# A change to a kernel

A Trainium2 kernel in Tile. Each change is traced through the code before it is run; then its result is given, and at the end why.

## The inputs

From the reference program:

~~~python
D_MODEL = 1024
BATCH = 1
SEQ = 256
DEPTH = 4
CHUNK = 64
Q_BLOCK = 128
N_MIXERS = 3
MLA_HEADS = 16
QK_NOPE = 64
QK_ROPE = 32
V_HEAD = 64
Q_LORA = 384
KV_LORA = 256
ROPE_THETA = 10000.0
CONV_WIDTH = 31
POOL_WINDOWS = (2, 4, 8, 16)
POOL_GROUPS = len(POOL_WINDOWS)
D_FF = 4 * D_MODEL
NORM_EPS = 1e-6
NEG_INF = -1e30
kernel_name = "hybrid_mla_conformer_pool_trunk"
_first_inputs = setup_inputs
_narrow_inputs = setup_inputs
~~~

The reference program's inputs, by name, type and shape:

~~~text
x: float32 [1, 256, 1024]
c: float32 [1, 1024]
positions: int32 [1, 256]
ada_w: float32 [4, 1024, 6144]
ada_b: float32 [4, 6144]
norm_g: float32 [4, 4, 1024]
mla_w_dq: float32 [2, 1024, 384]
mla_q_norm_g: float32 [2, 384]
mla_w_uq: float32 [2, 384, 1536]
mla_w_dkv: float32 [2, 1024, 288]
mla_kv_norm_g: float32 [2, 256]
mla_w_ukv: float32 [2, 256, 2048]
mla_w_o: float32 [2, 1024, 1024]
conv_w_pw1: float32 [1, 1024, 2048]
conv_b_pw1: float32 [1, 2048]
conv_w_dw: float32 [1, 31, 1024]
conv_b_dw: float32 [1, 1024]
conv_ln_g: float32 [1, 1024]
conv_ln_b: float32 [1, 1024]
conv_w_pw2: float32 [1, 1024, 1024]
conv_b_pw2: float32 [1, 1024]
pool_w: float32 [1, 4, 256, 256]
pool_b: float32 [1, 4, 256]
pool_scale: float32 [1, 1024]
ffn_w1: float32 [4, 1024, 4096]
ffn_w2: float32 [4, 4096, 1024]
~~~

## The kernel

This version passes the check below. Parts that the changes do not touch are left out, as marked.

~~~python
import math
from contextlib import ExitStack
import numpy as np
import concourse.bass as bass
import concourse.tile as tile
from concourse import mybir
from concourse.masks import make_identity
from concourse._compat import with_exitstack
F32 = mybir.dt.float32
F32R = mybir.dt.float32r
I32 = mybir.dt.int32
BF16 = mybir.dt.bfloat16
AF = mybir.ActivationFunctionType
ALU = mybir.AluOpType
AX = mybir.AxisListType
PSUM = bass.MemoryType.PSUM
P = 128
D = 1024
S = 256
NT = S // P
KT = D // P
DEPTH = 4
HEADS = 16
NOPE = 64
ROPE = 32
VH = 64
QL = 384
KVL = 256
QKD = NOPE + ROPE
CHUNK = 64
CW = 31
EPS = 1e-6
NEG = -1e30
HG = 4
NG = HEADS // HG
NFC = 16
SCALE = 1.0 / math.sqrt(QKD)
NRAW = 5
NADA = 4
NHL = 6
MV = (2, 4, 6)
LATE = 1
GFREE = 2
CF = 14
@with_exitstack
def tile_trunk(ctx: ExitStack, tc: tile.TileContext, x, cT, pos, invf, ada_w, ada_bg,
# ... lines 47 to 50 left out
    V = nc.vector
    A = nc.scalar
    G = nc.gpsimd
    T = nc.tensor
    cp = ctx.enter_context(tc.tile_pool(name="cp", bufs=1))
    raws = ctx.enter_context(tc.tile_pool(name="raws", bufs=NRAW))
    araws = ctx.enter_context(tc.tile_pool(name="araws", bufs=NADA))
    his = ctx.enter_context(tc.tile_pool(name="his", bufs=NHL))
    los = ctx.enter_context(tc.tile_pool(name="los", bufs=NHL))
    act = ctx.enter_context(tc.tile_pool(name="act", bufs=1))
    tmp = ctx.enter_context(tc.tile_pool(name="tmp", bufs=2))
    sm = ctx.enter_context(tc.tile_pool(name="sm", bufs=4))
    ps = ctx.enter_context(tc.tile_pool(name="ps", bufs=1, space=PSUM))
    dr = ctx.enter_context(tc.tile_pool(name="dr", bufs=3, space=bass.MemoryType.DRAM))
    def bank(tag, name):
        return ps.tile([P, 512], F32, tag=tag, name=name, bufs={"y": 4, "h": 3, "ada": 1}[tag])
    ctx.enter_context(tc.manual_schedule(engines={mybir.EngineType.SP}))
    ct_in = cp.tile([P, KT], F32, name="ct_in")
    nc.sync.dma_start(ct_in, cT)
    cp.tile([P, 16], F32, name="align_c")
    xs = cp.tile([P, NT, D], F32, name="xs")
    pos_sb = cp.tile([P, NT], I32, name="pos_sb")
    bg = cp.tile([P, 2, 512], F32, name="bg")
    G.memset(bg, 0.0)
    ident = cp.tile([P, P], F32, name="ident")
    make_identity(nc, ident)
    mhalf = cp.tile([P, 1], F32, name="mhalf")
    G.memset(mhalf, -0.5)
    ones_c = cp.tile([P, 32], F32, name="ones_c")
    G.memset(ones_c, 1.0)
    ones_f = cp.tile([P, P], F32, name="ones_f")
    G.memset(ones_f, 1.0)
    pick = cp.tile([40, 8], F32R, name="pick")
# ... lines 84 to 86 left out
    sh_cols = cp.tile([P, 40], F32, name="sh_cols")
    G.memset(sh_cols, 0.0)
    ones_r = cp.tile([1, P], F32R, name="ones_r")
    V.tensor_copy(ones_r, ones_f[0:1])
    c_act = cp.tile([P, KT, 32], F32, name="c_act")
    A.activation(c_act, ct_in.unsqueeze(2).to_broadcast([P, KT, 32]), AF.Silu)
    sm.tile([P, 40], F32, tag="align_s", name="align_s", bufs=1)
    HALF = (slice(0, 512), slice(512, 1024))
    def rsqrt_eps(*ms, eng=None):
        v = sm.tile([P, 1], F32, tag="v", name="v")
        if len(ms) == 1:
            G.tensor_scalar(v, ms[0], EPS, None, ALU.add)
        elif eng is V:
            line("dve", V.tensor_scalar(v, ms[0], ms[1], EPS, ALU.add, ALU.add))
        else:
            G.tensor_scalar(v, ms[0], ms[1], EPS, ALU.add, ALU.add)
        r = sm.tile([P, 1], F32, tag="r", name="r")
        gate["pow"] = G.tensor_tensor(r, v, mhalf, op=ALU.pow)
        return r
    last = {}
    def line(eng, ins):
        if eng in last:
            nosync(ins, last[eng])
        last[eng] = ins
        return ins
    def sq(src, n, acc):
        junk = tmp.tile([P, 512], BF16, tag="junk", name="junk", bufs=1)
        return A.activation(junk[:, :src.shape[-1]], src, AF.Square, scale=1.0 / math.sqrt(n),
                            accum_out=acc)
    gate = {"act": None, "dve": None, "pool": None, "pe": None, "free": 0}
    def nosync(ins, behind):
        tc.add_manual_dep(ins.ins, behind.ins.name,
                          mybir.DependencyInfo(mybir.DependencyClass.NoSync,
                                               mybir.DependencyReason.DATA),
                          reason="after the chain")
    def after(ins, eng):
        if gate[eng] is not None and -12 < gate["free"] <= 0:
            nosync(ins, gate[eng])
    fetched = {}
    def fetch(src):
        raw = raws.tile([P, D], F32, tag="raw", name="raw")[0:src.shape[0], 0:src.shape[1]]
        nc.sync.dma_start(raw, src)
        fetched[(src.tensor.name, src.offset)] = raw
    loaded = {}
    def load(src, pre=None, lined=False):
        key = (src.tensor.name, src.offset)
        if key in loaded:
            return loaded.pop(key)
        o = (slice(0, src.shape[0]), slice(0, src.shape[1]))
        if key not in fetched:
            fetch(src)
        raw = fetched.pop(key)
        if pre is not None:
            pre(raw)
        h = his.tile([P, D], F32R, tag="hi", name="hi")[o]
        l = los.tile([P, D], F32R, tag="lo", name="lo")[o]
        put = (lambda ins, eng: line(eng, ins)) if lined else after
        put(A.copy(h, raw), "act")
        put(V.tensor_tensor(l, raw, h.bitcast(F32), op=ALU.subtract), "dve")
        gate["free"] -= 1
        return h, l
    rows = {}
# ... lines 149 to 154 left out
    def ada_fetch(n):
        for _ in range(n):
            if nfetched[0] == len(todo):
                return
            i, g, k = todo[nfetched[0]]
            nfetched[0] += 1
            raw = araws.tile([P, 2048], F32, tag="araw", name="araw")
            nc.sync.dma_start(raw, ada_w[i, g, k])
            units.append((i, g, k, raw))
            if k == 5:
                nc.sync.dma_start(bg[0:P:32], ada_bg[i, g])
    ALL = range(KT)
    def ada(n, vec=()):
        for _ in range(n):
            if not units:
                ada_fetch(1)
            if not units:
                return
            i, g, k, raw = units.pop(0)
            if k == 0:
                grp.clear()
            if k in vec:
                ck = c_act[:, k, 0:1]
                first = "acc" not in grp
                if first:
                    grp["acc"] = sum_tiles()
                for h, acc in enumerate(grp["acc"]):
                    sl = slice(D * h, D * h + D)
                    if first:
                        V.tensor_scalar(acc, raw[:, sl], ck, None, ALU.mult)
                    else:
                        V.scalar_tensor_tensor(acc, raw[:, sl], ck, acc,
                                               op0=ALU.mult, op1=ALU.add)
            else:
                ada_mm(c_act[:, k, :], [raw[:, D * h:D * h + D] for h in range(2)],
                       k == KT - 1 and "acc" not in grp)
            if k == KT - 1:
                ada_flush(True)
                if defer[0] is None:
                    ada_row(i, g, grp["pt"])
                else:
                    defer[0].append((i, g, grp["pt"]))
    defer = [None]
    def ada_row(i, g, pt, put=lambda eng, ins: ins):
        row = act.tile([P, 512], F32, tag=f"row{g}", name=f"row{g}", bufs=2 if g == 1 else 1)
        put("dve", V.tensor_tensor(row, pt, bg[:, 0], op=ALU.add))
        if g == 1:
            put("dve", V.tensor_tensor(row, row, bg[:, 1], op=ALU.mult))
        else:
            put("dve", V.scalar_tensor_tensor(row[64:], row[64:], 1.0, bg[64:, 1],
                                              op0=ALU.add, op1=ALU.mult))
        rows[(i, g)] = row
    def sum_tiles():
        if scope[0] is None:
            return [tmp.tile([P, D], F32, tag="xa", name="acc") for _ in range(2)]
        t = scope[0].tile([P, 2 * D], F32, tag="acc", name="acc", bufs=1)
        return [t[:, 0:D], t[:, D:]]
    def ada_flush(stop=False):
        if "acc" in grp:
            ada_mm(ones_c, grp.pop("acc"), stop)
    def ada_mm(lhsT, raw, stop):
        first = "pt" not in grp
        if first:
            grp["pt"] = bank("ada", "adap")
        for j in range(4):
            mm = T.matmul(grp["pt"][32 * j:32 * j + 32, :], lhsT, raw[j // 2][:, HALF[j % 2]],
                          start=first, stop=stop)
            if gate["pe"] is not None:
                nosync(mm, gate["pe"])
        gate["ada"] = mm
    def first_unit(q, u, pt):
        raw = araws.tile([P, 2048], F32, tag="araw", name="araw")
        nc.sync.dma_start(raw, ada_w[0, 0, 2 * q + u])
        for k in range(4):
            T.matmul(pt[32 * k:32 * k + 32, :], c_act[:, 4 * u + k, :],
                     raw[:, 512 * k:512 * k + 512], start=(u == 0), stop=(u == 1))
    def first_cols(q, pt):
        row = tmp.tile([P, 512], F32, tag="v", name="row", bufs=3)
        V.tensor_copy(row, pt)
        b = bank("h", "cols")
        for n in range(4):
            gate["pe"] = T.matmul(b[:, n:n + 1], row[:, n * P:(n + 1) * P], sel,
                                  start=(n == 0), stop=(n == 3), skip_group_check=True)
        c4 = sm.tile([P, 4], F32, tag="c4", name="c4", bufs=2)
        V.tensor_tensor(c4, b[:, 0:4], bias4[:, q], op=ALU.add)
        V.tensor_tensor(c4[:, 2:4], c4[:, 2:4], gain4[:, q], op=ALU.mult)
        return c4
    bias4 = cp.tile([P, 4, 4], F32, name="bias4")
    gain4 = cp.tile([P, 4, 2], F32, name="gain4")
    sel = cp.tile([P, 1], F32, name="sel")
    def first_bias():
        V.tensor_reduce(sel, ident[:, 0:P:32], axis=AX.X, op=ALU.add)
        b = bank("h", "bgc")
        for a in range(2):
            for k in range(4):
                T.matmul(b[:, 16 * a + 4 * k:16 * a + 4 * k + 4], bg[:, a, k * P:(k + 1) * P],
                         ident[:, 0:P:32], start=(a == 0 and k == 0), stop=True,
                         skip_group_check=True)
        src = b[:, 0:32].rearrange("p (a g k t j) -> p a t j g k", a=2, g=2, k=2, t=2, j=2)
        dst = bias4.rearrange("p (j g) (t k) -> p t j g k", j=2, t=2)
# ... lines 255 to 258 left out
    def spread(t, row, j):
        d = dr.tile([2, 512], F32, tag="row", name="rowd")
        ins = nc.gpsimd.dma_start(d, row[64 * j:64 * j + 64:32])
        if gate["pool"] is not None:
            nosync(ins, gate["pool"])
        nc.gpsimd.dma_start(t, d.rearrange("a n -> (a n)").unsqueeze(0).to_broadcast([P, D]))
    def bcast(tag, row, j):
        t = act.tile([P, D], F32, tag=f"bc_{tag}", name=f"bc_{tag}")
        spread(t, row, j)
        bct[tag] = t
    sent = set()
    def gate_row(i):
        if (i, 1) in rows and i not in sent:
            sent.add(i)
            bcast("g", rows[(i, 1)], 0)
    def prep(row):
        bcast("a", row, 1)
        bct["sh"] = row
    def shift_rows(row=None):
        row = bct["sh"] if row is None else row
        b = bank("h", "sh_ps")
        for k in range(4):
            T.matmul(b[:, 2 * k:2 * k + 2], row[:, k * P:(k + 1) * P], ident[:, 0:33:32],
                     start=(k == 0), stop=(k == 3), skip_group_check=True)
        for a in (0, 32):
            A.copy(sh_cols[:, a:a + 8].rearrange("p (j k) -> p j k", j=2),
                   b[:, 0:8].rearrange("p (k j) -> p j k", j=2))
        b2 = bank("h", "shT_ps")
        T.transpose(b2[0:40, 0:P], sh_cols, ident)
        st = act.tile([40, P], F32R, tag="shT", name="shT")
        shc = act.tile([P, 64], F32, tag="shc", name="shc", bufs=2)[:, 0:KT]
        A.copy(shc.rearrange("p (j k) -> p j k", j=2),
               b[:, 0:8].rearrange("p (k j) -> p j k", j=2))
        bct["shc"] = shc
        A.copy(st, b2[0:40, 0:P])
        V.tensor_tensor(st[32:40], b2[32:40, 0:P], st[32:40].bitcast(F32), op=ALU.subtract)
        bct["shT"] = st
    def cols(ms):
        return [ms[:, n:n + 1] for n in range(ms.shape[-1])]
    def squares(t):
        ms = sm.tile([P, 2], F32, tag="ms", name="ms")
        for n, sl in enumerate(HALF):
            line("act", sq(xs[:, t, sl], D, ms[:, n:n + 1]))
        return ms
    def scaled(t):
        xa = tmp.tile([P, D], F32, tag="xa", name="xa")
        for h in range(2):
            sl = slice(512 * h, 512 * h + 512)
            line("dve", V.tensor_tensor(xa[:, sl], xs[:, t, sl], bct["a"][:, sl], op=ALU.mult))
        return xa
    def shifts(h, tag):
        b = bank(tag, "hT_ps")
        line("pe", T.matmul(b, bct["shT"],
                            pick[:, 4 * h:4 * h + 4].unsqueeze(2).to_broadcast([40, 4, P]),
                            start=True, stop=False, skip_group_check=True))
        return b
    def transposed0(xa, r):
        dg = tmp.tile([P, P], F32, tag="dg", name="dg")
        line("act", A.activation(dg, ident, AF.Copy, scale=r))
        bs = []
        for h in range(2):
            b = shifts(h, "h")
            for k in range(4):
                kk = 4 * h + k
                line("pe", T.matmul(b[:, k * P:(k + 1) * P], xa[:, kk * P:(kk + 1) * P], dg,
                                    start=False, stop=True, skip_group_check=True))
            bs.append(b.rearrange("p (k t) -> p k t", k=4))
        return bs
    def transposed1(r, hi, lo):
        xa = tmp.tile([P, D], F32, tag="xa", name="xa")
        bks = []
        for ks in ((0, 1), (2, 3), (4, 5, 6, 7)):
            sl = slice(ks[0] * P, (ks[-1] + 1) * P)
            line("dve", V.scalar_tensor_tensor(xa[:, sl], xs[:, 1, sl], r, bct["a"][:, sl],
                                               op0=ALU.mult, op1=ALU.mult))
# ... lines 334 to 341 left out
        for bk, o, sh in bks:
            gate["dve"] = line("dve", V.scalar_tensor_tensor(
                lo[o], bk, sh, hi[o].bitcast(F32), op0=ALU.add, op1=ALU.subtract))
    def planes():
        t = act.tile([P, 2, KT, S], F32R, tag="hT", name="hT")
        both[0] = t
        return [t[:, 0], t[:, 1]]
    both = [None]
    def start(hi, lo):
        def sums(t):
            ms = sm.tile([P, 2], F32, tag="ms", name="ms")
            for n in range(2):
                sq(xs[:, t, 512 * n:512 * n + 512], D, ms[:, n:n + 1])
            return rsqrt_eps(*cols(ms))
        def transposes(t):
            for kk in range(KT):
                line("pe", T.transpose(bs[kk // 2][:, (kk % 2) * S + t * P:(kk % 2) * S + t * P + P],
                                       xs[:, t, kk * P:(kk + 1) * P], ident))
        def root(t, r):
            dg = tmp.tile([P, P], F32, tag="dg", name="dg")
            A.activation(dg, ident, AF.Copy, scale=r)
            line("pe", T.matmul(rb[:, t * P:(t + 1) * P], ones_f, dg, start=(t == 0), stop=True,
                                skip_group_check=True))
        def down_weights(k):
            for src, w in ((w_dkv, KVL + ROPE), (w_dq, QL)):
                fetch(src[0].rearrange("p k n -> p (k n)")[:, w * k:w * (k + 2)])
        nc.sync.dma_start(xs[:, 0], x[0])
        nc.sync.dma_start(bg[0:P:32], ada_bg[0, 0])
# ... lines 370 to 372 left out
        for t in range(NT):
            rs.append(sums(t))
            transposes(t)
        rb = bank("h", "rb")
        for t in range(NT):
            root(t, rs[t])
        rbs = tmp.tile([P, 512], F32, tag="v", name="rbs", bufs=3)
        A.copy(rbs[:, 0:S], rb[:, 0:S])
        first_bias()
        xnT = [tmp.tile([P, D], F32, tag="xa", name="xnT") for _ in range(2)]
        xnT = [xnT[q // 2][:, 512 * (q % 2):512 * (q % 2) + 512] for q in range(4)]
        for q in range(4):
            V.tensor_tensor(xnT[q].rearrange("p (k t) -> p k t", k=2),
                            bs[q].rearrange("p (k t) -> p k t", k=2),
                            rbs[:, 0:S].unsqueeze(1).to_broadcast([P, 2, S]), op=ALU.mult)
        gate["cols"] = []
        for q in range(4):
            pt = bank("ada" if q % 2 == 0 else "h", "adaf")
# ... lines 391 to 396 left out
            c4 = first_cols(q, pt)
            gate["cols"].append(gate["pe"])
            v = tmp.tile([P, 512], F32, tag="v", name="hv", bufs=3)
            for k in range(2):
                kk = 2 * q + k
                sl = slice(S * k, S * k + S)
                line("act", A.activation(hi[:, kk], xnT[q][:, sl], AF.Identity,
                                         scale=c4[:, 2 + k:3 + k], bias=c4[:, k:k + 1]))
                line("dve", V.tensor_scalar(v[:, sl], xnT[q][:, sl], c4[:, 2 + k:3 + k],
                                            c4[:, k:k + 1], ALU.mult, ALU.add))
            for k in range(2):
                kk = 2 * q + k
                sl = slice(S * k, S * k + S)
                line("dve", V.tensor_tensor(lo[:, kk], v[:, sl], hi[:, kk].bitcast(F32),
                                            op=ALU.subtract))
        last.clear()
        ada_fetch(2)
        rope_tables()
        gate.update(act=None, dve=None)
    def small_loads():
        nc.sync.dma_start(qgs, q_g.rearrange("j p k -> p j k"))
        nc.sync.dma_start(kgs, kv_g.rearrange("j p k -> p j k"))
        for nm, src in (("b1", b_pw1), ("bd", b_dw), ("lg", ln_g), ("lb", ln_b)):
            nc.sync.dma_start(vecs[nm], src[0])
        nc.sync.dma_start(wd, w_dw[0])
    def y_squares(t, ys, n, ms):
        line("act", sq(ys[t][n], D, ms[:, n:n + 1]))
    def y_scaled(t, ys, h):
        v = tmp.tile([P, 512], F32, tag="v", name="v", bufs=3)
        line("dve", V.tensor_tensor(v, ys[t][h], bct["g"][:, HALF[h]], op=ALU.mult))
        return HALF[h], v
    def residual(t, vs, r):
        for sl, v in vs:
            line("dve", V.scalar_tensor_tensor(xs[:, t, sl], v, r, xs[:, t, sl],
                                               op0=ALU.mult, op1=ALU.add))
    def boundary(ys, units, planes=None, tokens=None, early=None, first=None):
        defer[0] = []
        ada(units)
        late, defer[0] = defer[0], None
        last.clear()
        final = planes is None and tokens is None
        m0, m1 = [sm.tile([P, 2], F32, tag="msy", name="msy") for _ in range(NT)]
        y_squares(0, ys, 0, m0)
        y_squares(0, ys, 1, m0)
        v0 = [y_scaled(0, ys, h) for h in range(2)]
        residual(0, v0, rsqrt_eps(*cols(m0)))
        if final:
            nc.sync.dma_start(out[0], xs[:, 0])
        else:
            ms = squares(0)
            xa = scaled(0)
        y_squares(1, ys, 0, m1)
        if not final:
            r = rsqrt_eps(*cols(ms))
            if tokens is not None:
                tokens(xa, r)
                low = early()
            else:
                bs = transposed0(xa, r)
        v1 = [y_scaled(1, ys, 0)]
        y_squares(1, ys, 1, m1)
        r1 = rsqrt_eps(*cols(m1), eng=V)
        v1.append(y_scaled(1, ys, 1))
        if final:
            for v in v1:
                residual(1, [v], r1)
                nc.sync.dma_start(out[1, :, v[0]], xs[:, 1, v[0]])
            return
        def fill0(h):
            o = (slice(None), slice(4 * h, 4 * h + 4), slice(0, P))
            line("act", A.copy(planes[0][o], bs[h]))
            return lambda: line("dve", V.tensor_tensor(
                planes[1][o], bs[h], planes[0][o].bitcast(F32), op=ALU.subtract))
        if tokens is None:
            low = [fill0(h) for h in range(2)]
        residual(1, v1, r1)
        ms = squares(1)
        r = rsqrt_eps(*cols(ms))
        if tokens is not None:
            xa = scaled(1)
            low[0]()
            tokens(xa, r)
            low[1]()
        else:
            for l in low:
                l()
            if first is not None:
                first(0)
            transposed1(r, *planes)
        for a in late:
            ada_row(*a, line)
        gate["pool"] = gate["pow"]
        gate["free"] = GFREE if first is None else 0
    def mm3(o, ah, al, bh, bl, start, stop, behind=None):
        mm = T.matmul(o, ah, bh, start=start, stop=False, skip_group_check=True)
        if behind is not None:
            nosync(mm, behind)
        T.matmul(o, ah, bl, start=False, stop=False, skip_group_check=True)
        return T.matmul(o, al, bh, start=False, stop=stop, skip_group_check=True)
    def colblock(src, hh, hl, name):
        parts = [load(src[p]) for p in range(2)]
        b = bank("h", name)
        def w(p, kk, f):
            s = (kk % 4) * 256 + f * P
            return parts[kk // 4][p][:, s:s + P]
        for kk in range(KT):
            for f in range(2):
                bf = b[:, S * f:S * f + S]
                T.matmul(bf, w(0, kk, f), hh[:, kk], start=(kk == 0 and f == 0), stop=False,
                         skip_group_check=True)
                T.matmul(bf, w(1, kk, f), hh[:, kk], start=False, stop=False,
                         skip_group_check=True)
        for kk in range(KT):
            for f in range(2):
                T.matmul(b[:, S * f:S * f + S], w(0, kk, f), hl[:, kk], start=False,
                         stop=(kk == KT - 1), skip_group_check=True)
        return b
    def headblock(src, hh, hl):
        parts = [load(src[p]) for p in range(2)]
        banks = []
        def tile_of(t):
            ts = slice(t * P, (t + 1) * P)
            b = bank("h", "h0")[:, 0:256]
            banks.append(b)
            n = 0
            for low in (False, True):
                for kk in range(KT):
                    wh, wl = parts[kk // 4]
                    c = slice(256 * (kk % 4), 256 * (kk % 4) + 256)
                    for st, mv in ((hl, wh),) if low else ((hh, wh), (hh, wl)):
                        line("pe", T.matmul(b, st[:, kk, ts], mv[:, c], start=(n == 0),
                                            stop=(n == 3 * KT - 1), skip_group_check=True))
                        n += 1
        return tile_of, banks
    def turned(first, r, put):
        tile_of, banks = first
        tile_of(1)
        g2 = bank("h", "gT")
        for t in range(NT):
            rt = r[:, 256 * t:256 * t + 256]
            put(rt, banks[t])
            for f in range(2):
                T.transpose(g2[:, 256 * f + P * t:256 * f + P * t + P],
                            rt[:, P * f:P * f + P], ident)
        return g2
    def colhalf(parts, pair, f, name):
        b = bank("h", name)
        def w(p, kk):
            s = (kk % 4) * 256 + f * P
            return parts[kk // 4][p][:, s:s + P]
        for kk in range(KT):
            T.matmul(b, w(0, kk), pair[:, :, kk], start=(kk == 0), stop=False,
                     skip_group_check=True)
        for kk in range(KT):
            T.matmul(b[:, 0:S], w(1, kk), pair[:, 0, kk], start=False, stop=(kk == KT - 1),
                     skip_group_check=True)
        return b
    def rowblock(srcs, lh, ll, y, first, last, tiles_first=False):
        parts = [s_ if isinstance(s_, tuple) else load(s_) for s_ in srcs]
        ks = range(len(parts))
        if last:
            order = [(k, t, ns) for t in range(NT) for ns in HALF for k in ks]
# ... lines 559 to 562 left out
        for k, t, ns in order:
            wh, wl = parts[k]
            ts = slice(t * P, (t + 1) * P)
            n = ns.start // 512
            mm = mm3(y[t][n][:, ns.start - 512 * n:ns.stop - 512 * n], lh[k][:, ts], ll[k][:, ts],
                     wh[:, ns], wl[:, ns], start=(first and k == 0), stop=(last and k == ks[-1]))
            if last:
                gate["pe"] = mm
    def y_banks():
        return [[bank("y", f"y{t}{n}") for n in range(2)] for t in range(NT)]
    def ffn(i, h, units, ahead, mid, first):
# ... lines 574 to 577 left out
        with tc.tile_pool(name=f"ffn{i}", bufs=3) as fp:
            scope[0] = fp
            pend = []
            for c in range(NFC):
                r = fp.tile([P, 512], F32, tag="r", name="r", bufs=2)
                gh = fp.tile([P, 512], F32R, tag="gh", name="gh")
                gl = fp.tile([P, 512], F32R, tag="gl", name="gl")
                if c == 0:
                    def put(rt, b):
                        A.activation(rt, b, AF.Relu)
                        A.activation(rt, rt, AF.Square)
# ... lines 589 to 621 left out
    def halves(g):
        return [g[:, 0:S], g[:, S:]]
    cs = cp.tile([P, NT, 2, 16], F32, name="cs")
    sn = cp.tile([P, NT, 2, 16], F32, name="sn")
    def rope_tables():
        nc.sync.dma_start(pos_sb, pos)
        fr = cp.tile([P, 16], F32, name="fr")
        nc.sync.dma_start(fr, invf.to_broadcast([P, 16]))
        pf = sm.tile([P, NT], F32, tag="pf", name="pf", bufs=1)
        V.tensor_copy(pf, pos_sb)
        ang = sm.tile([P, NT, 16], F32, tag="ang", name="ang", bufs=1)
# ... lines 633 to 635 left out
        kq = sm.tile([P, NT, 16], F32, tag="kq", name="kq", bufs=1)
# ... lines 637 to 657 left out
    def rope(t, src, dst, nh):
        def bc(tab):
            return tab[:, t].unsqueeze(1).to_broadcast([P, nh, 2, 16])
        X = src.rearrange("p h (a f) -> p h a f", a=2)
        w = nh * ROPE
        pool = sm if nh == 1 else tmp
        ab = pool.tile([P, 2 * w], F32, tag="ra" if nh == 1 else "xa", name="ra", bufs=2)
# ... lines 665 to 670 left out
    def mla(i, h, units, ahead):
# ... lines 672 to 674 left out
        with tc.tile_pool(name=f"mla{i}", bufs=1) as mp:
            qg, kg = qgs[:, j], kgs[:, j]
            kT = mp.tile([P, HG, S], F32, name="kT")
            qT = mp.tile([P, HG, S], F32, name="qT")
            ends = mp.tile([P, 2, NT, 128], F32, name="ends")[:, :, :, 0:QKD + 2]
# ... lines 680 to 683 left out
            qr = mp.tile([P, NT, HEADS, ROPE], F32, name="qr")
# ... lines 685 to 697 left out
            def stats(bs, rank):
                ms = sm.tile([P, 2], F32, tag="ms", name="ms")
                for t in range(NT):
                    line("act", sq(bs[t][:, :rank], rank, ms[:, t:t + 1]))
                v = sm.tile([P, 2], F32, tag="v2", name="v2", bufs=2)
                G.tensor_scalar(v, ms, EPS, None, ALU.add)
                r = sm.tile([P, 2], F32, tag="r2", name="r2", bufs=2)
                G.tensor_tensor(r, v, mhalf.to_broadcast([P, 2]), op=ALU.pow)
                return r
            def normed(bs, rank, r, nm, behind=None):
                pbs = [bank("h", f"{nm}T") for _ in range((rank + 255) // 256)]
                for t in range(NT):
                    cn = tmp.tile([P, D], F32, tag="xa", name="cn")
# ... lines 711 to 719 left out
            def gained(pts, gains, nm):
                hi = mp.tile([P, len(pts), S], F32R, name=f"{nm}_hi")
                lo = mp.tile([P, len(pts), S], F32R, name=f"{nm}_lo")
                for k, b in enumerate(pts):
                    line("act", A.activation(hi[:, k], b, AF.Copy, scale=gains[:, k:k + 1]))
                for k, b in enumerate(pts):
                    line("dve", V.scalar_tensor_tensor(lo[:, k], b, gains[:, k:k + 1],
                                                       hi[:, k].bitcast(F32),
                                                       op0=ALU.mult, op1=ALU.subtract))
                return hi, lo
# ... lines 730 to 750 left out
            def up_weights(g):
                fetch(w_ukv[j, g])
                fetch(w_uq[j, g])
            oh, ol = planes()
            def last_rows():
                n = QKD + 2
                b = bank("h", "ends_ps")
                for w in range(2):
                    for t in range(NT):
                        c0 = w * S + t * P
                        T.transpose(b[0:n, c0:c0 + P], ends[:, w, t], ident)
                A.copy(qT[NOPE:n], b[NOPE:n, 0:S].unsqueeze(1).to_broadcast([n - NOPE, HG, S]))
                V.tensor_copy(kT[NOPE:n],
                              b[NOPE:n, S:].unsqueeze(1).to_broadcast([n - NOPE, HG, S]))
            def heads(dst, b):
                b = b.rearrange("p (f t) -> p f t", f=2)
                A.copy(dst[0:NOPE, 0:HG:2], b[0:NOPE])
                V.tensor_copy(dst[0:NOPE, 1:HG:2], b[NOPE:])
            def keys(g):
                v_ = mp.tile([P, NT, HG, VH], F32, tag="v", name="v_sb", bufs=2)
# ... lines 771 to 787 left out
            def query_rope():
                ws = [w_qr0, w_qr1]
                for t in range(NT):
                    b = bank("h", "qr_ps")
                    ts = slice(t * P, (t + 1) * P)
                    for k in range(3):
                        wh, wl = ws[k // 2]
                        c = slice(512 * (k % 2), 512 * (k % 2) + 512)
                        mm3(b, cqh[:, k, ts], cql[:, k, ts], wh[:, c], wl[:, c],
                            start=(k == 0), stop=(k == 2))
                    rope(t, b.rearrange("p (h d) -> p h d", h=HEADS), qr[:, t], HEADS)
# ... lines 799 to 816 left out
            def project(g):
                if g == 1:
                    ada(units[1], vec)
                v_ = keys(g)
                if g == 0:
                    last_rows()
                    query_rope()
                queries(g)
                return kT, qT, v_
            def scores(g, kT, qT, v_, tag="y"):
                n = QKD + 2
                p0 = mp.tile([P, HG, P], F32, tag="p0", name="p0")
                p1 = mp.tile([P, HG, S], F32, tag="p1", name="p1")
                mx = sm.tile([P, NT, HG], F32, tag="mx", name="mx")
                nm = sm.tile([P, NT, HG], F32, tag="nm", name="nm")
                su = sm.tile([P, NT, HG], F32, tag="su", name="su")
                rc = sm.tile([P, NT, HG], F32, tag="rc", name="rc")
# ... lines 834 to 852 left out
            def values(g, p0, p1, v_, tag="y"):
                ptA = mp.tile([P, HG, S], F32, tag="ptA", name="ptA")
                ptB = mp.tile([P, HG, P], F32, tag="p0", name="ptB")
# ... lines 856 to 876 left out
            def out_rows(g):
                rowblock([w_o[j, 2 * g + k] for k in range(2)],
                         [oh[:, 2 * g + k] for k in range(2)],
                         [ol[:, 2 * g + k] for k in range(2)], y, g == 0, False)
# ... lines 881 to 901 left out
    def conv(i, h, units, ahead, first):
        j = i // 3
        hh, hl = h
        with tc.tile_pool(name=f"conv{i}", bufs=1) as vp:
            scope[0] = vp
            i32 = vp.tile([P, 32], F32, name="i32")
# ... lines 908 to 911 left out
            up = [vp.tile([P, 288], F32, name=f"up{k}") for k in range(3)]
# ... lines 913 to 916 left out
            def taps(m, u4, dg, c0, w):
                b = bank("h", "dw_ps")
                for mm in range(8):
                    for q in range(4):
                        T.matmul(b[32 * q:32 * q + 32, 0:w], dg[:, mm, q, :],
                                 u4[:, q, mm + c0:mm + c0 + w], start=(mm == 0), stop=(mm == 7))
                uc = vp.tile([P, 512], F32, tag="uc", name="uc", bufs=2)
                A.activation(uc[:, 0:w], b[:, 0:w], AF.Identity, bias=vecs["bd"][:, m:m + 1])
                for t in range(w // P):
                    T.transpose(ctok[c0 // P + t][m // 4][:, (m % 4) * P:(m % 4) * P + P],
                                uc[:, t * P:(t + 1) * P], ident)
            def diags(m):
                dg = vp.tile([P, 8, 4, 32], F32, tag="dg", name="dg", bufs=2)
                V.tensor_tensor(dg, wd[:, m].rearrange("p (a b) -> p a b", a=8).unsqueeze(3)
                                .to_broadcast([P, 8, 4, 32]),
                                i32.unsqueeze(1).unsqueeze(1).to_broadcast([P, 8, 4, 32]),
                                op=ALU.mult)
                return dg
            def spread_taps(m, ud):
                u4 = vp.tile([P, 4, 264], F32, tag="u4", name="u4", bufs=3)
                for jj in range(4):
                    nc.sync.dma_start(u4[32 * jj:32 * jj + 32],
                                      ud[:, :, 8 * jj:8 * jj + 264].rearrange("b r t -> r b t"))
                return m, u4
# ... lines 941 to 943 left out
            for m in range(KT):
# ... lines 945 to 947 left out
                if m == 0:
                    hb = turned(first, vp.tile([P, 512], F32, tag="uc", name="r0", bufs=2), A.copy)
                else:
                    hb = colblock(w_pw1[j, m], hh, hl, "pw1")
                sg = vp.tile([P, S], F32, tag="sg", name="sg", bufs=2)
                sgi = A.activation(sg, hb[:, S:], AF.Sigmoid, bias=vecs["b1"][:, 8 + m:9 + m])
                u = up[m % 3]
                V.scalar_tensor_tensor(u[:, 30:286], hb[:, :S], vecs["b1"][:, m:m + 1], sg,
                                       op0=ALU.add, op1=ALU.mult)
                ud = dr.tile([4, 32, 288], F32, tag="ud", name="ud")
                nc.sync.dma_start(ud.rearrange("b r t -> (b r) t"), u)
                uds.append((m, ud))
                if m > 0:
                    pend.append(spread_taps(*uds.pop(0)))
                if m > 0:
                    dgs.append(diags(m - 1))
                if len(pend) == 2:
                    taps(*pend.pop(0), dgs.pop(0), 0, S)
                ada(units[m], vec=ALL)
                gate_row(i)
            pend.append(spread_taps(*uds.pop(0)))
            dgs.append(diags(KT - 1))
            b2h, b2l = load(b_pw2[j])
            wp = [load(w_pw2[j, k]) for k in range(4)]
            nosync(A.activation(vp.tile([P, 1], F32, name="warm"), vecs["lb"][:, 0:1], AF.Silu),
                   sgi)
# ... lines 974 to 980 left out
            for t in range(NT):
                st = sm.tile([P, 2, 6], F32, tag="st", name="st")
                for n in range(2):
                    V.bn_stats(st[:, n], ctok[t][n])
                mv = sm.tile([P, 2], F32, tag="mv", name="mv")
                V.bn_aggr(mv, st)
                r = rsqrt_eps(mv[:, 1:2])
                xn = tmp.tile([P, D], F32, tag="xa", name="un")
                for n in range(2):
                    V.tensor_scalar(xn[:, 512 * n:512 * n + 512], ctok[t][n], mv[:, 0:1], r,
                                    ALU.subtract, ALU.mult)
                un.append(xn)
            ada(units[8])
            ada_flush()
            scope[0] = None
            y = y_banks()
            for t in range(NT):
                ts = slice(t * P, (t + 1) * P)
                for n in range(2):
                    ns = slice(512 * n, 512 * n + 512)
                    T.matmul(y[t][n], ones_r, b2h[:, ns], start=True, stop=False, skip_group_check=True)
                    T.matmul(y[t][n], ones_r, b2l[:, ns], start=False, stop=False, skip_group_check=True)
                for g in range(2):
                    b = bank("h", "sT_ps")
# ... lines 1005 to 1007 left out
                    sv = vp.tile([P, 4, 264], F32, tag="u4", name="sv", bufs=3)
                    sv = sv.rearrange("p a b -> p (a b)")[:, 0:512].rearrange("p (a b) -> p a b",
                                                                              a=4)
                    for k in range(4):
                        kk = 4 * g + k
                        A.activation(sv[:, k], b[:, k * P:(k + 1) * P], AF.Silu,
                                     scale=vecs["lg"][:, kk:kk + 1], bias=vecs["lb"][:, kk:kk + 1])
                    o = (slice(None), slice(4 * g, 4 * g + 4), ts)
                    V.tensor_copy(sh_[o], sv)
                    V.tensor_tensor(sl_[o], sv, sh_[o].bitcast(F32), op=ALU.subtract)
            rowblock(wp, [sh_[:, k] for k in range(4)],
                     [sl_[:, k] for k in range(4)], y, False, False, tiles_first=True)
            ada_fetch(ahead)
            rowblock([w_pw2[j, 4 + k] for k in range(4)], [sh_[:, 4 + k] for k in range(4)],
                     [sl_[:, 4 + k] for k in range(4)], y, False, True)
        return y
    def pool_consts(pp, j):
        psc = pp.tile([P, D], F32, name="psc")
        nc.sync.dma_start(psc, pool_s[j].to_broadcast([P, D]))
        band = pp.tile([P, 4, NT, P + 16], F32, name="band")
        nc.sync.dma_start(band, pool_band)
        shb = pp.tile([P, D], F32, name="shb")
        spread(shb, bct["sh"], 0)
        return psc, band, shb
    def pool(i, head, consts, units, ahead):
        j = i // 3
        psc, band, shb = consts
        def gains(raw):
            r = raw.rearrange("p (g k d) -> p g k d", g=2, k=2)
            for g in range(2):
                sl = 512 * gains.n + 256 * g
                V.tensor_tensor(r[:, g], r[:, g],
                                psc[:, sl:sl + 256].unsqueeze(1).to_broadcast([P, 2, 256]),
                                op=ALU.mult)
            gains.n += 1
        gains.n = 0
        for k in range(2):
            fetch(pool_w[j, k])
        fetch(pool_b[j])
        wp = [load(pool_w[j, k], gains) for k in range(2)]
        bias = fetched.pop((pool_b[j].tensor.name, pool_b[j].offset))
        V.tensor_tensor(bias, bias, psc[0:1, :], op=ALU.mult)
        hs = []
        ph, pl = planes()
        def tokens(xa, r):
            for h in range(2):
                sl = slice(512 * h, 512 * h + 512)
                line("dve", V.scalar_tensor_tensor(xa[:, sl], xa[:, sl], r, shb[:, sl],
                                                   op0=ALU.mult, op1=ALU.add))
            hs.append(xa)
        def means(t, h, b=None):
            if b is None:
                b = bank("h", "pT_ps")
                for k in range(4 if t else 0):
                    kk = 4 * h + k
                    T.matmul(b[:, k * P:k * P + 16], hs[0][:, kk * P:(kk + 1) * P],
                             band[:, kk // 2, 0, P:P + 16], start=(k == 0), stop=False,
                             skip_group_check=True)
                if t and len(hs) == 1:
                    return b
            for k in range(4):
                kk = 4 * h + k
                T.matmul(b[:, k * P:(k + 1) * P], hs[t][:, kk * P:(kk + 1) * P],
                         band[:, kk // 2, t, 0:P], start=(t == 0 and k == 0), stop=True,
                         skip_group_check=True)
            o = (slice(None), slice(4 * h, 4 * h + 4), slice(t * P, (t + 1) * P))
            b = b.rearrange("p (k t) -> p k t", k=4)
            gate["act"] = line("act", A.copy(ph[o], b))
            def low():
                gate["dve"] = line("dve", V.tensor_tensor(pl[o], b, ph[o].bitcast(F32),
                                                          op=ALU.subtract))
            return low
        ahead1 = []
        def early():
            low = [means(0, h) for h in range(2)]
            ahead1.append(means(1, 0))
            return low
        head(tokens=tokens, early=early)
        for low in [means(1, 0, ahead1[0]), means(1, 1)]:
            low()
        gate["free"] = 0
        bcast("g", rows[(i, 1)], 0)
        prep(rows[(i, 2)])
        ada(units)
        y = y_banks()
        for t in range(NT):
            ts = slice(t * P, (t + 1) * P)
            for n in range(2):
                T.matmul(y[t][n], ones_f[0:1], bias[:, 512 * n:512 * n + 512], start=True,
                         stop=False, skip_group_check=True)
            for low in range(2):
                for g in range(4):
                    for k in range(2):
                        ws = slice((2 * (g % 2) + k) * 256, (2 * (g % 2) + k) * 256 + 256)
                        for q in ((0, 1), (0,))[low]:
                            T.matmul(y[t][g // 2][:, 256 * (g % 2):256 * (g % 2) + 256],
                                     (ph, pl)[low][:, 2 * g + k, ts], wp[g // 2][q][:, ws],
                                     start=False, stop=(low == 1 and k == 1),
                                     skip_group_check=True)
        return y
    MIX = {
        0: ([2, 4, 2, 3, 3, 2], 0, 1),
        1: ([0, 0, 2, 0, 1, 2, 1, 0, 1], 2, 3),
        2: (2, 4, 3),
        3: ([0, 0, 0, 0, 0, 0], 0, 0),
    }
    FF = {
        0: ([1, 1, 1, 1, 1, 2, 1, 1, 1, 1, 1, 1, 1, 1, 0, 0], 1, 3),
        1: ([1, 1, 1, 2, 1, 1, 2, 1, 1, 2, 1, 1, 1, 1, 0, 0], 2, 4),
        2: ([1, 1, 1, 1, 2, 1, 2, 1, 2, 1, 1, 2, 1, 2, 1, 0], 2, 0),
        3: ([0] * NFC, 0, 0),
    }
    qgs = cp.tile([P, q_g.shape[0], 3], F32, name="qgs")
    kgs = cp.tile([P, kv_g.shape[0], 2], F32, name="kgs")
    vecs = {nm: cp.tile([P, w], F32, name=f"cv_{nm}")
            for nm, w in (("b1", 16), ("bd", 8), ("lg", 8), ("lb", 8))}
    wd = cp.tile([P, KT, 32], F32, name="wd")
    y = consts = None
    for s in range(nsub + 1):
        i, m = s // 2, s % 2
        sched = (FF if m else MIX).get(i)
        def head(**kw):
            boundary(y, sched[1], **kw)
        if s == nsub:
            boundary(y, 0)
        elif m == 0 and i % 3 == 2:
            y = pool(i, head, consts, sched[0], sched[2])
            pp.close()
        else:
            hi, lo = planes()
            first = None
            if m or i % 3 == 1:
                first = headblock(w1[i, 0] if m else w_pw1[i // 3, 0], hi, lo)
            if s == 0:
                start(hi, lo)
                small_loads()
            else:
                head(planes=(hi, lo), first=first and first[0])
            if m:
                if i % 3 == 1:
                    pp = ExitStack()
                    pool_p = pp.enter_context(tc.tile_pool(name=f"pool{i + 1}", bufs=1))
                def mid():
                    if i + 1 < DEPTH:
                        prep(rows[(i + 1, 0)])
                        if (i + 1) % 3 != 2:
                            shift_rows()
                    if i % 3 == 1:
                        nonlocal consts
                        consts = pool_consts(pool_p, (i + 1) // 3)
                        shift_rows(rows[(i + 1, 2)])
# ... lines 1159 to 1162 left out
def layout(inp):
    def f(a):
        return np.ascontiguousarray(np.asarray(a))
# ... lines 1166 to 1215 left out
    o["pool_s"] = f(n["pool_scale"].reshape(npl, 1, D))
    band = np.zeros((4, S, S), np.float32)
    for g in range(4):
        for t in range(S):
            n_ = min(t + 1, 2 << g)
            band[g, t - n_ + 1:t + 1, t] = np.float32(1.0) / np.float32(n_)
            band[g, t, t] -= np.float32(1.0)
    o["pool_band"] = np.zeros((P, 4, NT, P + 16), np.float32)
    o["pool_band"][:, :, 0] = band[:, :P, :P + 16].transpose(1, 0, 2)
    o["pool_band"][:, :, 1, :P] = band[:, P:, P:].transpose(1, 0, 2)
    o["w1"] = f(n["ffn_w1"].reshape(DEPTH, 2, 4, P, NFC, 256).transpose(0, 4, 1, 3, 2, 5)
                .reshape(DEPTH, NFC, 2, P, D))
    o["w2"] = f(n["ffn_w2"].reshape(DEPTH, 4 * KT, P, D))
    return o
_OUT = (NT, P, D)
def kernel(**inputs):
# ... lines 1232 to 1237 left out
    for name, a in layout(inputs).items():
        arrays[f"in_{name}_dram"] = a
        args.append(nc.dram_tensor(f"in_{name}_dram", a.shape, _mybir.dt.from_np(a.dtype),
                                   kind="ExternalInput").ap())
    args.append(nc.dram_tensor("out_0_dram", _OUT, _mybir.dt.from_np(np.dtype("float32")),
# ... lines 1243 to 1248 left out
~~~

## The check

Each version is built for the chip and then run in the instruction-level simulator with its race detector on. The run must end, and the outputs must be finite and agree with the reference within bounds. A version can fail by a data race, a semaphore race, a deadlock, NaN or inf, wrong values, a read of memory that it has not written, or a refusal by the build. The simulator fills memory that was never written with NaN and refuses most reads of bytes that still belong to an earlier tile. Tile gives a tile its slot at its first write; tiles of one tag take their slots in the order in which the code first writes them, while other ready work may be reordered; a deadlock over slots is found when the kernel is built.

## Change 1, to the kernel above

~~~diff
--- before.py
+++ after.py
@@ -216,9 +216,13 @@
         first = "pt" not in grp
         if first:
             grp["pt"] = bank("ada", "adap")
-        for j in range(4):
+        mm = None
+        for j in (2, 3, 0, 1):
+            prev = mm
             mm = T.matmul(grp["pt"][32 * j:32 * j + 32, :], lhsT, raw[j // 2][:, HALF[j % 2]],
                           start=first, stop=stop)
+            if prev is not None:
+                nosync(mm, prev)
             if gate["pe"] is not None:
                 nosync(mm, gate["pe"])
         gate["ada"] = mm
@@ -448,15 +452,16 @@
         y_squares(1, ys, 0, m1)
         if not final:
             r = rsqrt_eps(*cols(ms))
-            if tokens is not None:
-                tokens(xa, r)
-                low = early()
-            else:
+            if tokens is None:
                 bs = transposed0(xa, r)
         v1 = [y_scaled(1, ys, 0)]
+        if tokens is not None:
+            tokens(xa, r)
         y_squares(1, ys, 1, m1)
         r1 = rsqrt_eps(*cols(m1), eng=V)
         v1.append(y_scaled(1, ys, 1))
+        if tokens is not None:
+            low = early()
         if final:
             for v in v1:
                 residual(1, [v], r1)
@@ -470,13 +475,17 @@
         if tokens is None:
             low = [fill0(h) for h in range(2)]
         residual(1, v1, r1)
+        if tokens is not None:
+            low[0][0]()
         ms = squares(1)
         r = rsqrt_eps(*cols(ms))
         if tokens is not None:
+            low[1][0]()
+            early()
             xa = scaled(1)
-            low[0]()
+            low[0][1]()
             tokens(xa, r)
-            low[1]()
+            low[1][1]()
         else:
             for l in low:
                 l()
@@ -1055,66 +1064,83 @@
                 line("dve", V.scalar_tensor_tensor(xa[:, sl], xa[:, sl], r, shb[:, sl],
                                                    op0=ALU.mult, op1=ALU.add))
             hs.append(xa)
-        def means(t, h, b=None):
-            if b is None:
-                b = bank("h", "pT_ps")
-                for k in range(4 if t else 0):
-                    kk = 4 * h + k
-                    T.matmul(b[:, k * P:k * P + 16], hs[0][:, kk * P:(kk + 1) * P],
-                             band[:, kk // 2, 0, P:P + 16], start=(k == 0), stop=False,
-                             skip_group_check=True)
-                if t and len(hs) == 1:
-                    return b
+        def spill(h):
+            b = bank("h", "pT_ps")
             for k in range(4):
                 kk = 4 * h + k
-                T.matmul(b[:, k * P:(k + 1) * P], hs[t][:, kk * P:(kk + 1) * P],
-                         band[:, kk // 2, t, 0:P], start=(t == 0 and k == 0), stop=True,
-                         skip_group_check=True)
+                line("pe", T.matmul(b[:, k * P:k * P + 16], hs[0][:, kk * P:(kk + 1) * P],
+                                    band[:, kk // 2, 0, P:P + 16], start=(k == 0), stop=False,
+                                    skip_group_check=True))
+            return b
+        def means(t, h, b=None):
+            b = b or bank("h", "pT_ps")
+            for k in range(4):
+                kk = 4 * h + k
+                gate["pe"] = line("pe", T.matmul(
+                    b[:, k * P:(k + 1) * P], hs[t][:, kk * P:(kk + 1) * P],
+                    band[:, kk // 2, t, 0:P], start=(t == 0 and k == 0), stop=True,
+                    skip_group_check=True))
             o = (slice(None), slice(4 * h, 4 * h + 4), slice(t * P, (t + 1) * P))
             b = b.rearrange("p (k t) -> p k t", k=4)
-            gate["act"] = line("act", A.copy(ph[o], b))
+            def high():
+                gate["act"] = line("act", A.copy(ph[o], b))
             def low():
                 gate["dve"] = line("dve", V.tensor_tensor(pl[o], b, ph[o].bitcast(F32),
                                                           op=ALU.subtract))
-            return low
-        ahead1 = []
+            return high, low
+        def product(t, low):
+            ts = slice(t * P, (t + 1) * P)
+            for g in range(4):
+                for k in range(2):
+                    ws = slice((2 * (g % 2) + k) * 256, (2 * (g % 2) + k) * 256 + 256)
+                    for q in ((0, 1), (0,))[low]:
+                        line("pe", T.matmul(y[t][g // 2][:, 256 * (g % 2):256 * (g % 2) + 256],
+                                            (ph, pl)[low][:, 2 * g + k, ts], wp[g // 2][q][:, ws],
+                                            start=False, stop=(low == 1 and k == 1),
+                                            skip_group_check=True))
+        def biased(t):
+            for n in range(2):
+                line("pe", T.matmul(y[t][n], ones_f[0:1], bias[:, 512 * n:512 * n + 512],
+                                    start=True, stop=False, skip_group_check=True))
+        y = []
+        spilt = []
         def early():
-            low = [means(0, h) for h in range(2)]
-            ahead1.append(means(1, 0))
-            return low
+            if not spilt:
+                parts = [means(0, h) for h in range(2)]
+                spilt.append(spill(0))
+                return parts
+            y.extend(y_banks())
+            biased(0)
+            product(0, 0)
         head(tokens=tokens, early=early)
-        for low in [means(1, 0, ahead1[0]), means(1, 1)]:
+        for k in range(2):
+            fetch(w1[i, 0, k])
+        ada_fetch(ahead)
+        spilt.append(spill(1))
+        parts = [means(1, h, spilt[h]) for h in range(2)]
+        for high, _ in parts:
+            high()
+        for _, low in parts:
             low()
         gate["free"] = 0
         bcast("g", rows[(i, 1)], 0)
         prep(rows[(i, 2)])
+        biased(1)
+        product(0, 1)
+        product(1, 0)
+        product(1, 1)
         ada(units)
-        y = y_banks()
-        for t in range(NT):
-            ts = slice(t * P, (t + 1) * P)
-            for n in range(2):
-                T.matmul(y[t][n], ones_f[0:1], bias[:, 512 * n:512 * n + 512], start=True,
-                         stop=False, skip_group_check=True)
-            for low in range(2):
-                for g in range(4):
-                    for k in range(2):
-                        ws = slice((2 * (g % 2) + k) * 256, (2 * (g % 2) + k) * 256 + 256)
-                        for q in ((0, 1), (0,))[low]:
-                            T.matmul(y[t][g // 2][:, 256 * (g % 2):256 * (g % 2) + 256],
-                                     (ph, pl)[low][:, 2 * g + k, ts], wp[g // 2][q][:, ws],
-                                     start=False, stop=(low == 1 and k == 1),
-                                     skip_group_check=True)
         return y
     MIX = {
         0: ([2, 4, 2, 3, 3, 2], 0, 1),
-        1: ([0, 0, 2, 0, 1, 2, 1, 0, 1], 2, 3),
+        1: ([0, 0, 2, 0, 1, 2, 1, 1, 0], 1, 3),
         2: (2, 4, 3),
         3: ([0, 0, 0, 0, 0, 0], 0, 0),
     }
     FF = {
-        0: ([1, 1, 1, 1, 1, 2, 1, 1, 1, 1, 1, 1, 1, 1, 0, 0], 1, 3),
-        1: ([1, 1, 1, 2, 1, 1, 2, 1, 1, 2, 1, 1, 1, 1, 0, 0], 2, 4),
-        2: ([1, 1, 1, 1, 2, 1, 2, 1, 2, 1, 1, 2, 1, 2, 1, 0], 2, 0),
+        0: ([1, 1, 2, 1, 1, 2, 1, 1, 2, 1, 1, 1, 1, 1, 0, 0], 1, 3),
+        1: ([2, 1, 1, 2, 1, 2, 1, 2, 1, 2, 1, 2, 1, 2, 0, 0], 1, 4),
+        2: ([1, 1, 1, 1, 1, 1, 1, 1, 1, 1, 2, 1, 1, 2, 1, 0], 1, 0),
         3: ([0] * NFC, 0, 0),
     }
     qgs = cp.tile([P, q_g.shape[0], 3], F32, name="qgs")
~~~

### Trace

1. Hunks in order.
 - `ada_mm`: quadrant order becomes `(2, 3, 0, 1)`, with NoSync edges between the four (PSUM tag `ada`).
 - `boundary`: for the pool mixer, `tokens` moves behind `y_scaled(1, ys, 0)` and `early` behind `y_scaled(1, ys, 1)`. The high copies become separate calls, and `early()` is called a second time.
 - `pool`: `means` is split into `spill`, `means`, `high` and `low` (tag `h`, 3 banks). `product` and `biased` on tag `y` start inside the head. Two `w1` fetches and `ada_fetch(ahead)` are added.
 - `MIX`, `FF`: unit counts are redistributed.

2. `ada_mm`. Does the new order break accumulation? Each matmul writes `[32 * j:32 * j + 32]` with `start=first`. The Trainium skill's PSUM page says a first matmul clears bits for the bank times the quadrants it writes, so four starts in four quadrants stay independent in any order. Operands still follow `raw[j // 2]`, `HALF[j % 2]`. The edges go 2→3→0→1, each to an earlier PE instruction, as does `gate["pe"]`. `gate["ada"]` is the last of the chain. No cycle arises.

3. Unit counts. One group is 8 units. The list behind `todo` is left out; `start` handles (0,0), which leaves 11 groups, 88 units.
 - Old: 16 + (1+15) + (2+7) + (2+17) + (4+2) + (2+20) = 88.
 - New: 16 + (1+17) + (1+7) + (1+21) + (4+2) + (1+17) = 88.
 Every group is still consumed.

4. Is a row used before it exists? Cumulative counts:
 - FF0: old reaches 24 at c=5 and 32 at c=13. New runs 18, 19, 21, 22, 23, 25 at c=5, 32 at c=11, 34 at the end.
 - Conv: old reaches 40 at m=6. New starts at 35, reaches 37 at m=2, 38 at m=4, 40 at m=5, and ends at 42.
 - FF1: old 48 at c=3, 56 at c=9, 60 at the end. New 45, 46, 47, 49 at c=3, 56 at c=8, 64 at c=13.
 - Pool: both stand at or above 64 after the head (64 old, 68 new), then 66 and 70.
 - FF2: new 71 after the head, 72 at c=0, 88 at c=14. Old also reaches 88 at c=14.
 At the places that decide, the new count is not later than the old one. Thus `rows[(i, 1)]` and `rows[(i, 2)]` in `pool`, and the rows for `mid`, exist.

5. Conv now runs units 41 and 42, `(2,0,0)` and `(2,0,1)`, through `vec=ALL`. k=0 does `grp.clear()`, then `sum_tiles` asks for a second `acc` tile with `bufs=1`. Could that stall? The first was handed to `ada_flush(True)` at unit 40, m=5, a PE read behind an older gate, so its slot is released. After m=7, `ada(units[8])` is zero and `ada_flush()` sends the second sum with `start=first` true, into a bank freed by `ada_row`. That is before `scope[0] = None` and before the pool closes. Unit 43 then finds `"pt" in grp` and accumulates.

6. FF0 now ends in mid-group (34). Whether `ffn` flushes at its end is in left-out lines; FF1 ended in mid-group (60) in the old schedule, so such an end is a known state of that code.

7. `bg` is overwritten when k=5 is fetched. Is the earlier row traced by then? That requires six or more outstanding units to fail. In the pool, `ahead` of FF1 is 4 and the boundary takes 4. Then `ada_fetch(3)` brings units 69 to 71, k=4, 5, 6, `ada(2)` takes two, and the FF2 boundary takes the third. `ada_row` of the previous group was traced at unit 64, before that DMA. At most 4 `araw` slots are in use. No boundary that takes units now ends on a multiple of 8, so the deferred list stays empty.

8. `raw` slots, 5 of them. The pool fetches `pool_w` twice, `pool_b`, then `w1` twice: exactly five. SP order is program order; for their slots the two `w1` DMAs wait only for old FF1 weights to be split. The keys match: `headblock(w1[i, 0])` loads `src[p]`, the same offset as `w1[i, 0, k]`.

9. `boundary` with `tokens`. The DVE line becomes `y_scaled(1,0)`, `tokens`, the eps add, `y_scaled(1,1)`, `residual(1)`, `scaled(1)`, `low[0][1]`, `tokens`, `low[1][1]`. The ACT line is `squares(0)`, squares of y1, high 0, `squares(1)`, high 1. High 0 waits for `means(0,0)`, which waits for the first `tokens`, which waits for `squares(0)`; all earlier. Is high 0 before its low? `low[0][0]()` precedes `low[0][1]()`, and likewise for index 1. Note that `low[1][0]()` also precedes the second `early()`.

10. `xa`, 2 slots: `hs[0]` and `hs[1]`. `spill(1)` reads `hs[0]` after `scaled(1)` has taken the other slot, and no third `xa` tile is requested until the pool is done. `ada` there has no `vec`.

11. `h`, 3 banks. `means(0,0)`, `means(0,1)` and `spill(0)` fill three. `spill(1)` is a fourth and waits for the readers of the first, high 0 and low 0, both in the head and neither waiting on it. PE line: means 0, spill 0, `biased(0)`, `product(0,0)`, spill 1, means 1. Does low 0 wait for something behind spill 1? It needs `scaled(1)` on the DVE line, which needs `xs` and `bct["a"]`. There is no circle.

12. `spill` starts with `start=(k == 0)` and later k overwrite where bits are clear. `means(1, h, spilt[h])` uses `start=False`: columns 0 to 15 of each block add, the rest overwrite. `spilt[0]` comes from `early`, `spilt[1]` from `spill(1)`, matching h. `b = b or bank(...)` tests a tile for truth; no printed line shows that this fails.

13. `y`, 4 banks, all held by the old `ys`. Can `biased(0)` get a slot? By then both squares and all `y_scaled` of `ys` are traced before it, and `residual` reads `v`, not PSUM. Two old banks are released and `y[0][0]`, `y[0][1]` take them; `y[1]` is first written in `biased(1)`. The outer `y` seen by `head` stays the old list, since `pool` has its own. `y.extend(y_banks())` gives `y[0]` and `y[1]`.

14. `product(0, 0)` reads `ph[:, 2g+k, 0:128]`, all eight kk. High 0 and high 1 of t=0 are traced before `early()`, so the data edge exists. `product(0, 1)` reads `pl`, written by both lows. `product(1, ·)` follows both highs and lows of t=1. `wp` and `bias` are written before `head`. `biased(t)` starts each full bank first, and each product adds; the set of terms equals the old one.

15. `gate["pe"]` is now the last means matmul. Later `ada` matmuls sit behind it, and it waits on none of them. The next `planes()` tile is first written after these products release `hT`.

16. Weighing: no fault was found. The riskiest new access is the early write of `y[0]` while the old `ys` banks are being drained. What remains is the left-out `ffn` flush and the truth test. The forecast is that the version should pass.

Verdict before the run: it passes the check (chance of passing: 82 in 100).

### Result

The version passed the check. It also gave the right result on a Trainium2 chip.

## Why change 1 passed

A near version read memory that it had not written, or went out of bounds:

~~~text
RuntimeError: Attempt to read data for sbuf tensor hT_6401 (id: 1019) accessed memory that's potentially conflicting with
  - hT_4611 (line 350, id: 708)
~~~

From that version to this one:

~~~diff
--- before.py
+++ after.py
@@ -482,4 +482,5 @@
         if tokens is not None:
             low[1][0]()
+            early()
             xa = scaled(1)
             low[0][1]()
@@ -1102,12 +1103,14 @@
                 line("pe", T.matmul(y[t][n], ones_f[0:1], bias[:, 512 * n:512 * n + 512],
                                     start=True, stop=False, skip_group_check=True))
-        y = y_banks()
+        y = []
         spilt = []
         def early():
-            parts = [means(0, h) for h in range(2)]
-            spilt.append(spill(0))
+            if not spilt:
+                parts = [means(0, h) for h in range(2)]
+                spilt.append(spill(0))
+                return parts
+            y.extend(y_banks())
             biased(0)
             product(0, 0)
-            return parts
         head(tokens=tokens, early=early)
         for k in range(2):
~~~

The change starts the first product inside the head. `product(0, 0)` reads `ph` at t=0, all eight kk, and those bytes are written only by the two `high()` copies. The place where this could most easily break is the trace order of these copies and the product. The second `early()` stands after `low[0][0]()` and `low[1][0]()`, so both copies are traced first and the matmuls get a data dependency on them.

The near version called `early()` once. That call ran `biased(0)` and `product(0, 0)` before it returned `parts`, so neither high copy had been traced. The product read a new hT tile that had no first write, while its bytes still belonged to the older one. The message names exactly such a pair, `hT_6401` against `hT_4611`. Tag `hT` sits in `act`, with `bufs=1`. The `if not spilt` split and the added call are the lines that decide; the move of `y_banks()` into the callback also differs.

The rule comes from the message and the stated check: a tile owns its slot from its first write, and Tile can order a read only after a write already traced. The later `y.extend(y_banks())` changes little, since a slot is taken at the first write. The new version ran correctly on the chip; no chip run of the near version is shown.

The trace in hindsight. Step 14 decided it: "High 0 and high 1 of t=0 are traced before `early()`". Step 9 had already noted that `low[1][0]()` precedes the second call. Step 16 ranked the early write of `y[0]` as riskiest; the near run points to the `ph` read instead.

The unit counts in steps 3 to 5 and 7 recount correctly, both sums being 88. Step 4's "the rows for `mid`" rests on the left-out order of `todo`: `mid` in FF1 needs `rows[(2, 2)]`, yet the old schedule ended FF1 at 60, so plain group order cannot hold there. Step 6 rested on left-out `ffn`. The pass settles both, and step 12's doubt about `b or bank(...)`.

To carry over. When a consumer is moved ahead into a callback whose producer copies are returned as closures, check that each closure is called, in trace order, before the consumer reads the new tile.
